# A change to a kernel

A Trainium2 kernel in Tile. Each change is traced through the code before it is run; then its result is given, and at the end why.

## The inputs

From the reference program:

~~~python
D_MODEL = 1024
BATCH = 1
SEQ = 512
DEPTH = 1
N_MEM = 256
EPS = 1e-6
ML_HEADS = 4
ML_QK_DIM = 128
ML_V_DIM = D_MODEL // ML_HEADS
ML_CHUNK = 64
ML_QK_W = ML_HEADS * ML_QK_DIM
ML_V_W = ML_HEADS * ML_V_DIM
FX_HEADS = 8
FX_HEAD_DIM = D_MODEL // FX_HEADS
FX_BLOCK = 128
FX_W = FX_HEADS * FX_HEAD_DIM
XA_HEADS = 4
XA_HEAD_DIM = D_MODEL // XA_HEADS
N_GROUPS = 4
EXPERTS_PER_GROUP = 8
N_EXPERTS = N_GROUPS * EXPERTS_PER_GROUP
TOP_K = 2
D_EXPERT = D_MODEL // 2
IN_SPLITS = (ML_QK_W, ML_QK_W, ML_V_W, ML_V_W, ML_HEADS, ML_HEADS,
             FX_W, FX_W, FX_W, FX_HEADS, D_MODEL, D_MODEL)
D_IN = 2 * ML_QK_W + 2 * ML_V_W + 2 * ML_HEADS + 3 * FX_W + FX_HEADS + 2 * D_MODEL
kernel_name = 'hybrid_mlstm_fox_hmoe_block'
_drawn_inputs = setup_inputs
def setup_inputs(seed: int = 0) -> dict:
    key = jax.random.key(seed)
    ks = jax.random.split(key, 32)
    f32 = jnp.float32
    L = DEPTH
    def nrm(k, shape, scale):
        return jax.random.normal(k, shape, f32) * scale
    def gain(k, shape):
        return 1.0 + 0.05 * jax.random.normal(k, shape, f32)
    return {
        'x': nrm(ks[0], (BATCH, SEQ, D_MODEL), 1.0),
        'mem': nrm(ks[1], (BATCH, N_MEM, D_MODEL), 1.0),
        'g_mix': gain(ks[2], (L, D_MODEL)),
        'w_in': nrm(ks[3], (L, D_MODEL, D_IN), D_MODEL ** -0.5),
        'b_ml_i': nrm(ks[4], (L, ML_HEADS), 0.1),
        'b_ml_f': jnp.linspace(3.0, 6.0, ML_HEADS, dtype=f32) + nrm(ks[5], (L, ML_HEADS), 0.1),
        'b_fx_f': jnp.linspace(1.0, 5.0, FX_HEADS, dtype=f32) + nrm(ks[6], (L, FX_HEADS), 0.1),
        'b_gate_ml': nrm(ks[7], (L, D_MODEL), 0.02),
        'b_gate_fx': nrm(ks[8], (L, D_MODEL), 0.02),
        'g_ml_head': gain(ks[9], (L, ML_V_W)),
        'w_proj_ml': nrm(ks[10], (L, ML_V_W, D_MODEL), ML_V_W ** -0.5),
        'w_proj_fx': nrm(ks[11], (L, FX_W, D_MODEL), FX_W ** -0.5),
        'w_out': nrm(ks[12], (L, D_MODEL, D_MODEL), D_MODEL ** -0.5),
        'g_xq': gain(ks[13], (L, D_MODEL)),
        'g_xmem': gain(ks[14], (L, D_MODEL)),
        'w_xq': nrm(ks[15], (L, D_MODEL, D_MODEL), D_MODEL ** -0.5),
        'w_xkv': nrm(ks[16], (L, D_MODEL, 2 * D_MODEL), D_MODEL ** -0.5),
        'w_xo': nrm(ks[17], (L, D_MODEL, D_MODEL), D_MODEL ** -0.5),
        'g_moe': gain(ks[18], (L, D_MODEL)),
        'w_rg': nrm(ks[19], (L, D_MODEL, N_GROUPS), D_MODEL ** -0.5),
        'b_rg': nrm(ks[20], (L, N_GROUPS), 0.01),
        'w_re': nrm(ks[21], (L, D_MODEL, N_EXPERTS), D_MODEL ** -0.5),
        'b_re': nrm(ks[22], (L, N_EXPERTS), 0.01),
        'w_gate': nrm(ks[23], (L, N_EXPERTS, D_MODEL, D_EXPERT), D_MODEL ** -0.5),
        'w_up': nrm(ks[24], (L, N_EXPERTS, D_MODEL, D_EXPERT), D_MODEL ** -0.5),
        'w_down': nrm(ks[25], (L, N_EXPERTS, D_EXPERT, D_MODEL), D_EXPERT ** -0.5),
        'g_final': gain(ks[26], (D_MODEL,)),
    }
def setup_inputs(seed=0):
    import zlib
    import numpy as np
    out = dict(_drawn_inputs(seed))
    spreads = {}
    factors = {'b_ml_i': 64.0,
     'b_gate_ml': 5.953,
     'b_gate_fx': 6.421,
     'g_xq': 3.392,
     'g_xmem': 4.158,
     'b_rg': 39.07,
     'b_re': 34.312,
     'g_moe': 3.833}
    for name, (base, spread) in spreads.items():
        noise = np.random.default_rng([zlib.crc32(name.encode()), seed]).standard_normal(out[name].shape)
        drawn = base * np.exp(spread * noise) if base else spread * noise
        out[name] = jnp.asarray(drawn.astype(out[name].dtype))
    for name, factor in factors.items():
        out[name] = (out[name] * factor).astype(out[name].dtype)
    return out
~~~

## The kernel

This version passes the check below. Parts that the changes do not touch are left out, as marked.

~~~python
from contextlib import ExitStack
import numpy as np
import concourse.bass as bass
import concourse.tile as tile
from concourse import bacc, bass_utils, mybir
from concourse.masks import make_identity
F32 = mybir.dt.float32
F32R = mybir.dt.float32r
BF = mybir.dt.bfloat16
F16 = mybir.dt.float16
I32 = mybir.dt.int32
U32 = mybir.dt.uint32
AF = mybir.ActivationFunctionType
OP = mybir.AluOpType
AX = mybir.AxisListType
PSUM = bass.MemoryType.PSUM
P = 128
T = 512
NB = T // P
D = 1024
KB = D // P
EPS = 1e-6
XS = 1024.0
FAR = 1.0e6
BIG = 1.0e30
ML_H, ML_DK, ML_DV = 4, 128, 256
FX_H, FX_D = 8, 128
XA_H, XA_D = 4, 256
N_MEM = 256
NG, EPG, NE = 4, 8, 32
DE = 512
CAP = 64
# ... lines 33 to 38 stand in the diff
C_FXQ, C_FXK, C_FXV = 3080, 4104, 5128
C_GML, C_GFX = 6160, 7184
class Ctx:
    pass
def emit(ctx, tc, a):
    nc = tc.nc
    V, S, G, TE, SP = nc.vector, nc.scalar, nc.gpsimd, nc.tensor, nc.sync
    consts = ctx.enter_context(tc.tile_pool(name="consts", bufs=1))
    dram = ctx.enter_context(tc.tile_pool(name="dram", bufs=1, space=bass.MemoryType.DRAM))
    accp = ctx.enter_context(tc.tile_pool(name="accp", bufs=4, space=PSUM))
    attp = ctx.enter_context(tc.tile_pool(name="attp", bufs=2, space=PSUM))
    small = ctx.enter_context(tc.tile_pool(name="small", bufs=8))
    def acc():
        return accp.tile([P, 512], F32, name="acc", tag="acc")
    def pss():
        return attp.tile([P, 512], F32, name="pss", tag="s")
    def pso():
        return attp.tile([P, 512], F32, name="pso", tag="o")
    def left(name, bufs=1):
        return tc.tile_pool(name=name, bufs=bufs, side="left", reuse_waits="tile")
    def right(name, bufs=1):
        return tc.tile_pool(name=name, bufs=bufs, side="right", reuse_waits="tile")
    ident = consts.tile([P, P], F32, name="ident")
    make_identity(nc, ident)
# ... lines 63 to 71 left out
    def rpow(v, n=1, p=P):
        r = small.tile([P, n], F32, name="rpow", tag="rpow")
        G.tensor_tensor(r[:p], v, mhalf[:p, 0:1].to_broadcast([p, n]), op=OP.pow)
        return r
    def mm3(out, ah, al, bh, bl, start, stop, **kw):
        TE.matmul(out, ah, bh, start=start, stop=False, **kw)
        TE.matmul(out, ah, bl, start=False, stop=False, **kw)
        TE.matmul(out, al, bh, start=False, stop=stop, **kw)
    wp = None
    wx = []
    def load_w(src, k0, nk, c0, n):
# ... lines 83 to 85 left out
        pool, nb = (wx[1], 3) if i == 0 else (wp, 3)
        raw = pool.tile([P, 1024], F32, name="wraw", tag="wraw", bufs=nb)
        SP.dma_start(raw.rearrange("p (j n) -> p j n", j=nk),
                     src[k0 * P:(k0 + nk) * P, c0:c0 + n].rearrange("(j p) n -> p j n", p=P))
        if i == 3:
            h = wx[1].tile([P, 1024], F32R, name="wh", tag="wraw", bufs=3)
            l = wx[1].tile([P, 1024], F32R, name="wl", tag="wraw", bufs=3)
        else:
            h = wp.tile([P, 1024], F32R, name="wh", tag="wh", bufs=2)
            l = wp.tile([P, 1024], F32R, name="wl", tag="wl", bufs=2)
# ... lines 96 to 99 left out
        for _ in g:
            pass
    def proj_cols_g(src, c0, hh, hl, ntok, evac):
        ps = [acc(), acc()]
        for k0 in range(0, KB, 4):
            wh, wl = load_w(src, k0, 4, c0, 256)
# ... lines 106 to 113 left out
    def proj_cols(*args):
        drain(proj_cols_g(*args))
    class Rows:
        def __init__(self, src, c0, hh, hl, nb, evac):
            self.a = src, c0, hh, hl, nb, evac
            self.ps = [acc() for _ in range(nb // 2)]
        def load(self, k0):
            return load_w(self.a[0], k0, 4, self.a[1], 256)
        def block(self, k0, w, tb):
            _, _, hh, hl, _, _ = self.a
# ... lines 124 to 130 left out
        def half(self, k0):
            w = self.load(k0)
            for tb in range(self.a[4]):
                yield from self.block(k0, w, tb)
# ... lines 135 to 143 left out
    def proj_rows(*args):
        r = Rows(*args)
        drain(r.half(0))
        drain(r.half(4))
        r.done()
    def split(h, l, src, scale=None):
        if scale is None:
            S.activation(h, src, AF.Copy)
            V.tensor_sub(l, src, h.bitcast(F32))
        else:
            S.activation(h, src, AF.Copy, scale=scale)
            V.scalar_tensor_tensor(l, src, scale, h.bitcast(F32), op0=OP.mult, op1=OP.subtract)
    def rstd_of(src, pool, n=D):
        junk = pool.tile([P, n], F32, name="junk", tag="junk")
        ss = small.tile([P, 1], F32, name="ss", tag="ss")
        S.activation(junk, src, AF.Square, accum_out=ss)
# ... lines 160 to 162 left out
    def bcast_vec(pool, src, name, q=G):
# ... lines 164 to 166 left out
    def norm_t(src, gb, pool, hh, hl, tb):
# ... lines 168 to 170 left out
        for j0 in range(0, KB, 4):
            pt = pss()
# ... lines 173 to 178 left out
    wp = ctx.enter_context(left("wp"))
# ... lines 180 to 187 left out
    with left("px") as px:
        xts = []
        for tb in range(NB):
            xts.append(px.tile([P, D], F32, name="xt", tag="xt", bufs=4))
# ... lines 192 to 194 left out
        for tb in range(NB):
# ... lines 196 to 202 left out
    def transpose_rows(dst, rows, n):
        pt = pss()
# ... lines 205 to 210 left out
    def gates():
        with left("pg") as pg:
            ps = acc()
# ... lines 214 to 229 left out
            mr = pg.tile([4, T], F32, name="mr")
# ... lines 231 to 240 left out
        return (yp.tile([P, T], F32R, name="yh", tag="yh"), yp.tile([P, T], F32R, name="yl", tag="yl"))
    s_at = ExitStack()
    at = s_at.enter_context(left("at"))
# ... lines 244 to 252 left out
    def qk_evac(store, scale=None):
# ... lines 254 to 293 left out
    def ml_head(hd, q, k, v, th):
        bc = bc_row(hd)
        ph, pl = ptile()
# ... lines 297 to 312 left out
        for tb in range(NB):
# ... lines 314 to 332 left out
        for c in range(2):
            pt = pso()
# ... lines 335 to 349 left out
    def fx_head(hd, q, k, v, v0):
        bc = bc_row(4 + hd)
        ph, pl = ptile()
        for tb in range(NB):
            n = (tb + 1) * P
            s = pss()
            nm = max(n, 256)
# ... lines 357 to 369 left out
            pt = pso()
# ... lines 371 to 393 left out
    def gate_proj(c, cg, wname, y, bcol, done):
        th = [None, None]
        yh = [y[k][0] for k in range(KB)]
        yl = [y[k][1] for k in range(KB)]
        def eg(i, ps):
            nb = 2 * c + i
# ... lines 400 to 406 left out
        V.scalar_tensor_tensor(A[nb], th, 1.0, ps, op0=OP.add, op1=OP.mult)
# ... lines 408 to 418 left out
    X1 = [X1a[:, tb] for tb in range(NB)]
    for tb in range(NB):
# ... lines 421 to 426 left out
        V.scalar_tensor_tensor(th, th, 1.0, ps, op0=OP.add, op1=OP.mult)
# ... lines 428 to 456 left out
    for c in range(4):
        rw = resid_rows(a["w_out"], [m[0] for m in MG], [m[1] for m in MG], c)
        if c < 3:
            drain(rw.half(0))
            drain(rw.half(4))
# ... lines 462 to 467 left out
    rt_ = router_consts(ctx, nc, a, left, colsv[:, 24:32])
# ... lines 469 to 474 left out
        for tb in range(NB):
            norm_t(X1[tb], gxq, xq, XH, XL, tb)
    for c in range(4):
        def ek(i, ps, c=c):
# ... lines 479 to 481 left out
        def ev(b, n, ps, c=c):
# ... lines 483 to 489 left out
    with right("xa") as xa, tc.manual_schedule(engines={mybir.EngineType.PE}):
        PTX = [(xa.tile([P, 2, T], F32R, name=f"pxh{i}"), xa.tile([P, 2, T], F32R, name=f"pxl{i}"))
# ... lines 492 to 499 left out
        def xa_head(hd, qs, fill):
            ph, pl = PTX[hd % 2]
            pts = [pso(), pso()]
            ws = {}
            def scores(tb):
                ts = slice(tb * P, (tb + 1) * P)
                s = pss()
                for i in range(2):
                    kt = KT[2 * hd + i]
                    mm3(s[:, :N_MEM], qs[i][0][:, ts], qs[i][1][:, ts], kt[0], kt[1], i == 0, i == 1)
                mx = small.tile([P, 1], F32, name="mx", tag="mx")
                V.reduce_max(mx, s[:, :N_MEM], axis=AX.X)
                V.tensor_scalar(mx, mx, -sc, None, op0=OP.mult)
                sm = small.tile([P, 1], F32, name="sm", tag="sm")
                w = xa.tile([P, N_MEM], F32, name="xw", tag="xw", bufs=3)
                S.activation(w, s[:, :N_MEM], AF.Exp, bias=mx[:, 0:1], scale=sc, accum_out=sm)
                V.reciprocal(sm, sm)
                V.tensor_scalar(w, w, sm[:, 0:1], None, op0=OP.mult)
                ws[tb] = w
            def turn(tb):
                for m in range(2):
                    TE.transpose(pts[m][:, tb * P:(tb + 1) * P], ws[tb][:, m * P:(m + 1) * P], ident)
# ... lines 522 to 533 left out
            for m in range(2):
                split(ph[:, m], pl[:, m], pts[m])
            fill(99)
            for c in range(2):
                o = pss()
                cs = slice(hd * 256 + c * P, hd * 256 + (c + 1) * P)
                for m in range(2):
                    mm3(o, VM[0][:, m, cs], VM[1][:, m, cs], ph[:, m], pl[:, m], m == 0, m == 1)
                split(OT[2 * hd + c][0], OT[2 * hd + c][1], o)
        qs = []
        drain(q_proj(0, qs))
        rows_o = []
        for hd in range(XA_H):
# ... lines 547 to 549 left out
            else:
                def first_halves():
                    for c in range(2):
                        rows_o.append(resid_rows(a["w_xo"], oth, otl, c))
                        yield from rows_o[c].half(0)
                g, per = first_halves(), 2
            def fill(n, g=g, per=per):
                for _ in range(n * per):
                    if next(g, "end") == "end":
                        return
            xa_head(hd, qs, fill)
            qs = nq
        for rw in rows_o:
            drain(rw.half(4))
            rw.done()
# ... lines 565 to 583 stand in the diff
            for _ in range(n):
                if next(g, "end") == "end":
                    return
        for w in ROUT.split():
            if w[0] == "w":
                go(fill[int(w[1])], int(w[2:] or 99))
            elif w[0] == "N":
                with tc.issue_after(router[-1].after_v):
                    router["N"](int(w[1]))
# ... lines 593 to 599 stand in the diff
    rc = c.pool = ctx.enter_context(left("rc"))
    c.gsc = rc.tile([P, KB], F32, name="gsc")
    V.tensor_scalar(c.gsc, gcol, 1.0 / XS, None, op0=OP.mult)
    c.wr = rc.tile([P, KB, NR], F32, name="wr")
    SP.dma_start(c.wr, a["w_r"])
    V.tensor_mul(c.wr, c.wr, c.gsc[:, :, None].to_broadcast([P, KB, NR]))
    c.br = rc.tile([P, NR], F32, name="br")
    G.dma_start(c.br, a["b_r"].to_broadcast([P, NR]))
    c.iot = rc.tile([P, T], F32, name="iot")
    G.iota(c.iot, pattern=[[1, T]], base=0, channel_multiplier=0, allow_small_or_imprecise_dtypes=True)
    c.iot64 = rc.tile([P, P], F32, name="iot64")
    G.iota(c.iot64.rearrange("p (a b) -> p a b", a=2), pattern=[[0, 2], [1, 64]], base=0, channel_multiplier=0,
           allow_small_or_imprecise_dtypes=True)
    c.tokn = rc.tile([P, NB], F32, name="tokn")
    G.iota(c.tokn, pattern=[[P, NB]], base=-2 * T, channel_multiplier=1, allow_small_or_imprecise_dtypes=True)
# ... lines 615 to 617 left out
    c.before = rc.tile([P, P], BF, name="before")
    G.affine_select(c.before, c.onesb, pattern=[[1, P]], compare_op=OP.is_gt, fill=0.0, base=0,
                    channel_multiplier=-1)
    c.Eb = rc.tile([P, NB, 2, NE], BF, name="eb")
    c.Ab = rc.tile([P, NB, NE], BF, name="ab")
    c.rk = rc.tile([P, NB, 2], F32, name="rk")
    c.R = rc.tile([P, NB, 2, P], F16, name="R")
    c.wf = rc.tile([P, NB, 2], F32, name="wf")
    c.gs = rc.tile([P, NB], F32, name="gs")
    c.dv = rc.tile([P, NB], F32, name="dv")
    c.pts = []
    c.code = rc.tile([P, NB, NE], F32, name="code")
    c.G0 = rc.tile([P, NB, P], F16, name="G0")
    c.GA = rc.tile([P, NB, P], F16, name="GA")
# ... lines 632 to 666 stand in the diff
        if not tTs:
            tTs.append(mraw.tile([P, 2, KB, P], F32, name="rsc", tag="mw", bufs=NRAW))
        tT = tTs[0][:, tb % 2]
        for j0 in range(0, KB, 4):
            pt = pss()
            for j in range(4):
                TE.transpose(pt[:, j * P:(j + 1) * P], X2[tb][:, j0 + j::KB], ident)
            ptv = pt.rearrange("p (j t) -> p j t", j=4)
            if j0 == 0:
                S.activation(tT[:, j0:j0 + 4], ptv, AF.Copy)
            else:
                V.tensor_copy(tT[:, j0:j0 + 4], ptv)
        ss = small.tile([P, 1], F32, name="ss", tag="ss")
        S.activation(c.XN[:, 0, tb].bitcast(BF), X2[tb], AF.Square, accum_out=ss)
        v = small.tile([P, 1], F32, name="vv", tag="vv")
        V.tensor_scalar(v, ss, 1.0 / (D * XS * XS), EPS / (XS * XS), op0=OP.mult, op1=OP.add)
        sq[tb] = rpow(v)
    def parts(tb):
        xh, xl = (c.XN[:, i, tb].rearrange("p (j q) -> p q j", j=KB) for i in range(2))
        xv = X2[tb].rearrange("p (q j) -> p q j", j=KB)
        c.after_s = S.activation(xh, xv, AF.Copy, scale=sq[tb][:, 0:1]).ins
        V.scalar_tensor_tensor(xl, xv, sq[tb][:, 0:1], xh, op0=OP.mult, op1=OP.subtract)
    def logits(tb):
# ... lines 690 to 692 left out
        lp = pso()
        for k in range(KB):
            TE.matmul(lp[:, :NR], tTs[0][:, i, k], c.wr[:, k], start=k == 0, stop=k == KB - 1)
        V.scalar_tensor_tensor(lgs[h][:, i], lp[:, :NR], sq[tb][:, 0:1], c.br, op0=OP.mult, op1=OP.add)
    def choose(h):
        lg, bs = lgs[h], slice(2 * h, 2 * h + 2)
# ... lines 699 to 707 left out
        V.tensor_tensor(oh, iot[:, None, :NG].to_broadcast([P, 2, NG]), gi.to_broadcast([P, 2, NG]), op=OP.is_equal)
        ex = rc.tile([P, 2, NG, EPG], F32, name="ex", tag="ex", bufs=1)
        V.tensor_mul(ex, lg[:, :, 8:].rearrange("p i (g e) -> p i g e", g=NG),
                     oh[:, :, :, None].to_broadcast([P, 2, NG, EPG]))
        es = rc.tile([P, 2, EPG], F32, name="es", tag="es", bufs=1)
        V.reduce_sum(es, ex.rearrange("p i g e -> p i e g"), axis=AX.X)
        for i in range(2):
            V.max(m8[:, i, 1], es[:, i])
        for i in range(2):
            V.max_index(i8[:, i, 1], m8[:, i, 1], es[:, i])
        idf = ids[h] = rc.tile([P, 2, 2], F32, name="idf", tag="idf", bufs=2)
        V.tensor_copy(idf, i8[:, :, 1, 0:2])
        V.scalar_tensor_tensor(idf, gi.to_broadcast([P, 2, 2]), float(EPG), idf, op0=OP.mult, op1=OP.add)
        V.tensor_tensor(Eb[:, bs], iot[:, None, None, :NE].to_broadcast([P, 2, 2, NE]),
                        idf[:, :, :, None].to_broadcast([P, 2, 2, NE]), op=OP.is_equal)
        V.tensor_add(Ab[:, bs], Eb[:, bs, 0], Eb[:, bs, 1])
    def place(h):
        bs, idf = slice(2 * h, 2 * h + 2), ids[h]
        pr = pso()
        for i in range(2):
            tb = 2 * h + i
            for t2 in range(tb + 1):
                TE.matmul(pr[:, i * NE:(i + 1) * NE], c.before if t2 == tb else c.onesb, Ab[:, t2],
                          start=t2 == 0, stop=t2 == tb)
        jk = rc.tile([P, 2, 2, NE], F32, name="jk", tag="jk", bufs=1)
        V.tensor_mul(jk, Eb[:, bs], pr[:, :2 * NE].rearrange("p (i e) -> p i e", i=2)[:, :, None, :]
                     .to_broadcast([P, 2, 2, NE]))
        V.reduce_sum(rk[:, bs], jk, axis=AX.X)
        cd = rc.tile([P, 2, 2], F32, name="cd", tag="cd", bufs=1)
        V.tensor_scalar(cd, rk[:, bs], CAP - 0.5, FAR, op0=OP.is_gt, op1=OP.mult)
        V.tensor_add(cd, cd, rk[:, bs])
        V.scalar_tensor_tensor(cd, idf, float(CAP), cd, op0=OP.mult, op1=OP.add)
        for tb in (2 * h, 2 * h + 1):
            c.after_v = c.hits(c.G0, c.GA, cd[:, tb % 2], tb)
    def numbers(h):
        bs = slice(2 * h, 2 * h + 2)
        jk = rc.tile([P, 2, 2, NE], F32, name="jk", tag="jk", bufs=1)
        rf = small.tile([P, 2, 2], F32, name="rf", tag="rf")
        V.tensor_scalar(rf, rk[:, bs], -FAR, None, op0=OP.add)
        V.tensor_mul(jk, Eb[:, bs], rf[:, :, :, None].to_broadcast([P, 2, 2, NE]))
        V.scalar_tensor_tensor(c.code[:, bs], jk[:, :, 0], FAR, jk[:, :, 1], op0=OP.add, op1=OP.add)
        Vj = rc.tile([P, 2, 2, NE], F16, name="Vj", tag="Vj", bufs=1)
        V.tensor_tensor(c.R[:, bs], c.iot64[:, None, None, :].to_broadcast([P, 2, 2, P]),
                        rk[:, bs, :, None].to_broadcast([P, 2, 2, P]), op=OP.is_equal)
        if not slots:
            slots.append(acc())
        for i in range(2):
            tb = 2 * h + i
            V.tensor_scalar(Vj[:, i], Eb[:, tb], c.tokn[:, tb:tb + 1], None, op0=OP.mult)
            for j in range(2):
                TE.matmul(slots[0][:, :NE], c.R[:, tb, j], Vj[:, i, j], start=(tb == 0 and j == 0),
                          stop=(tb == NB - 1 and j == 1))
            ngm = small.tile([P, 2], F32, name="ngm", tag="ngm")
            S.activation(ngm, m8s[h][:, i, :, 0], AF.Copy, scale=-1.0)
            ge = rc.tile([P, NG], F32, name="ge", tag="ge", bufs=1)
            gl_ = S.activation(ge, lgs[h][:, i, :NG], AF.Exp, bias=ngm[:, 0:1], accum_out=c.gs[:, tb:tb + 1])
            last = S.activation(c.dv[:, tb:tb + 1], m8s[h][:, i, 1, 1:2], AF.Exp, bias=ngm[:, 1:2])
        if h:
            warm = small.tile([P, 1], F32, name="warm", tag="warm")
            with tc.issue_after(gl_.ins), tc.issue_after(last.ins):
                S.activation(warm, c.gs[:, 0:1], AF.Silu)
            for i in range(2):
                rw = slice(i * 64, i * 64 + 64)
                V.tensor_scalar(tokf[rw], slots[0][rw, i:NE:2], 2.0 * T, None, op0=OP.add)
    def first(h):
        if not c.pts:
            c.pts += [pss(), pss()]
        for g, pt in enumerate(c.pts):
            for i in range(4):
                for j in range(4):
                    tb, k = 2 * h + i // 2, 4 * g + j
                    TE.matmul(pt[:, j * P:(j + 1) * P], c.XN[:, i % 2, tb, k * P:(k + 1) * P], c.G0[:, tb],
# ... lines 780 to 789 stand in the diff
    wf, onesb = c.wf, c.onesb
    sg = ctx.enter_context(left("sg"))
    gfin = sg.tile([P, D], F32, name="gfin")
    G.dma_start(gfin, a["g_final"].to_broadcast([P, D]))
    def weights():
        wpt = c.wparts
        dn = sg.tile([P, NB], F32, name="dn")
        V.scalar_tensor_tensor(dn, c.dv, 1.0, c.gs, op0=OP.add, op1=OP.mult)
        V.reciprocal(wf[:, :, 0], dn)
        V.tensor_mul(wf[:, :, 1], wf[:, :, 0], c.dv)
        rem = sg.tile([P, NB, 2], F32, name="rem")
        V.tensor_copy(wpt[:, :, :, 0], wf)
        V.tensor_sub(rem, wf, wpt[:, :, :, 0])
        V.tensor_copy(wpt[:, :, :, 1], rem)
        V.tensor_sub(rem, rem, wpt[:, :, :, 1])
        V.tensor_copy(wpt[:, :, :, 2], rem)
        pw = pss()
        for tb in range(NB):
            for j in range(2):
                Vw = sg.tile([P, 3, NE], BF, name="Vw", tag="Vw", bufs=1)
                V.tensor_mul(Vw, Eb[:, tb, j][:, None, :].to_broadcast([P, 3, NE]),
                             wpt[:, tb, j, :, None].to_broadcast([P, 3, NE]))
                TE.matmul(pw[:, :3 * NE], c.R[:, tb, j], Vw.rearrange("p a e -> p (a e)"),
                          start=tb + j == 0, stop=tb + j == NB)
        pwv = pw[:, :3 * NE].rearrange("p (v a b) -> p v a b", v=3, b=2)
        for h in range(2):
            r = slice(h * 64, h * 64 + 64)
            V.tensor_copy(wsl[r], pwv[r, 2, :, h])
            V.tensor_add(wsl[r], wsl[r], pwv[r, 1, :, h])
            V.tensor_add(wsl[r], wsl[r], pwv[r, 0, :, h])
    def counts():
        pc = pss()
        for tb in range(NB):
            TE.matmul(pc[:, :NE], onesb, Ab[:, tb], start=tb == 0, stop=tb == NB - 1)
        cnt = sg.tile([P, NE], F32, name="cnt")
        V.tensor_copy(cnt, pc[:, :NE])
        nt = sg.tile([P, NE], F32, name="nt")
        V.tensor_scalar(nt, cnt, CAP + 0.5, None, op0=OP.is_gt)
        for k in range(2, T // CAP):
            V.scalar_tensor_tensor(nt, cnt, k * CAP + 0.5, nt, op0=OP.is_gt, op1=OP.add)
        inc = sg.tile([P, NE], F32, name="inc")
        V.memset(cnt, 0.0)
        V.tensor_tensor_scan(inc, nt, cnt, 0.0, OP.add, OP.add)
# ... lines 833 to 855 stand in the diff
        for tb in range(NB):
            for i in range(2):
                e = 2 * p + i
# ... lines 859 to 918 stand in the diff
        for n in range(2):
            c = slice(n * 512, (n + 1) * 512)
            S.activation(yh[:k, c], o[n][:k], AF.Copy, scale=wcol)
            V.scalar_tensor_tensor(yl[:k, c], o[n][:k], wcol, yh[:k, c].bitcast(F32), op0=OP.mult, op1=OP.subtract)
        return yh, yl
    def places(tokcol, k=P):
# ... lines 925 to 1000 stand in the diff
    with tc.If(n_ov > 0):
        with left("ov") as ov:
            ocode = ov.tile([P, NB, 2], F32, name="ocode")
            base = ov.tile([P, NE], F32, name="base")
            V.tensor_sub(base, inc, nt)
            pv, pv2 = acc(), acc()
            for tb in range(NB):
                for j in range(2):
                    jk = ov.tile([P, NE], F32, name="ojk", tag="ojk", bufs=2)
                    bs = small.tile([P, 1], F32, name="obs", tag="obs")
                    V.scalar_tensor_tensor(jk, base, 1.0, Eb[:, tb, j], op0=OP.mult, op1=OP.mult, accum_out=bs)
                    r1 = rk[:, tb, j:j + 1]
                    q = small.tile([P, 1], F32, name="oq", tag="oq")
                    V.tensor_scalar(q, r1, CAP - 0.5, None, op0=OP.is_gt)
                    for k in range(2, T // CAP):
                        V.scalar_tensor_tensor(q, r1, k * CAP - 0.5, q, op0=OP.is_gt, op1=OP.add)
                    rr = small.tile([P, 1], F32, name="orr", tag="orr")
                    V.scalar_tensor_tensor(rr, q, -float(CAP), r1, op0=OP.mult, op1=OP.add)
                    ok = small.tile([P, 1], F32, name="ook", tag="ook")
                    V.tensor_scalar(ok, q, 0.5, None, op0=OP.is_gt)
                    n1 = small.tile([P, 1], F32, name="on1", tag="on1")
                    V.scalar_tensor_tensor(n1, q, -1.0, bs, op0=OP.add, op1=OP.add)
                    oc = ocode[:, tb, j:j + 1]
                    V.tensor_scalar(oc, ok, -FAR, FAR - CAP, op0=OP.mult, op1=OP.add)
                    V.tensor_add(oc, oc, r1)
                    V.scalar_tensor_tensor(oc, bs, float(CAP), oc, op0=OP.mult, op1=OP.add)
# ... lines 1027 to 1029 left out
                    V.tensor_scalar(N1, iot[:, :MAXOV], n1[:, 0:1], ok[:, 0:1], op0=OP.is_equal, op1=OP.mult)
                    Vj = ov.tile([P, 4, MAXOV], BF, name="oV", tag="oV", bufs=2)
                    V.tensor_mul(Vj[:, 0:3], N1[:, None, :].to_broadcast([P, 3, MAXOV]),
                                 c.wparts[:, tb, j, :, None].to_broadcast([P, 3, MAXOV]))
                    Tn = ov.tile([P, MAXOV], F16, name="oT", tag="oT", bufs=2)
                    V.tensor_scalar(Tn, N1, c.tokn[:, tb:tb + 1], None, op0=OP.mult)
                    first, last = tb + j == 0, tb + j == NB
                    TE.matmul(pv[:, :3 * MAXOV], R, Vj[:, 0:3].rearrange("p a e -> p (a e)"), start=first, stop=last)
                    TE.matmul(pv2[:, :MAXOV], R, Tn, start=first, stop=last)
            s5 = ov.tile([P, 4, MAXOV], F32, name="s5")
            V.tensor_copy(s5[:, 0:3], pv[:, :3 * MAXOV].rearrange("p (a e) -> p a e", a=3))
            V.tensor_scalar(s5[:, 3], pv2[:, :MAXOV], 2.0 * T, None, op0=OP.add)
            V.tensor_add(s5[:, 2], s5[:, 2], s5[:, 1])
            V.tensor_add(s5[:, 2], s5[:, 2], s5[:, 0])
            SP.dma_start(ov_d[0], s5[0:CAP, 3])
            SP.dma_start(ov_d[1], s5[0:CAP, 2])
            le = ov.tile([P, MAXOV, NE], BF, name="ole")
            V.tensor_tensor(le, inc[:, None, :].to_broadcast([P, MAXOV, NE]),
                            iot[:, :MAXOV, None].to_broadcast([P, MAXOV, NE]), op=OP.is_le)
            ef = ov.tile([P, MAXOV], F32, name="oef")
            V.reduce_sum(ef, le, axis=AX.X)
            V.tensor_scalar(ef, ef, float(NE - 1), None, op0=OP.min)
            ei = ov.tile([P, MAXOV], I32, name="oei")
            V.tensor_copy(ei, ef)
# ... lines 1054 to 1074 stand in the diff
        junk = wp.tile([P, D], F32, name="fj", tag="wh", bufs=2)
        S.activation(junk, X2[tb], AF.Square, accum_out=ss[:, tb:tb + 1])
        v = small.tile([P, 1], F32, name="vv", tag="vv")
        G.tensor_scalar(v, ss[:, tb:tb + 1], 1.0 / D, EPS, op0=OP.mult, op1=OP.add)
        r = rpow(v)
        V.scalar_tensor_tensor(X2[tb], X2[tb], r[:, 0:1], gfin, op0=OP.mult, op1=OP.mult)
        SP.dma_start(a["out"][tb * P:(tb + 1) * P, :], X2[tb])
_NAMES = ["x", "mem", "g_mix", "w_in", "w_gates", "gbias", "vecs", "w_proj_ml", "w_proj_fx",
          "w_out", "g_xq", "g_xmem", "w_xq", "w_xkv", "w_xo", "w_r", "b_r", "w_gate", "w_up",
          "w_down", "g_final"]
def kernel(x, mem, g_mix, w_in, b_ml_i, b_ml_f, b_fx_f, b_gate_ml, b_gate_fx, g_ml_head, w_proj_ml,
           w_proj_fx, w_out, g_xq, g_xmem, w_xq, w_xkv, w_xo, g_moe, w_rg, b_rg, w_re, b_re, w_gate,
           w_up, w_down, g_final):
# ... lines 1088 to 1090 left out
    wg = np.zeros((D, 36), np.float32)
# ... lines 1092 to 1098 left out
    wr = np.concatenate([f(w_rg)[0], np.zeros((D, 8 - NG), np.float32), f(w_re)[0]], axis=1)
    arrs = {
# ... lines 1101 to 1108 left out
        "w_gate": f(w_gate)[0], "w_up": f(w_up)[0], "w_down": f(w_down)[0],
# ... lines 1110 to 1114 left out
    for n in _NAMES:
        aps[n] = nc.dram_tensor(n, arrs[n].shape, F32, kind="ExternalInput").ap()
    aps["out"] = nc.dram_tensor("out", (T, D), F32, kind="ExternalOutput").ap()
    with tile.TileContext(nc, schedule_with_timeline_sim=True) as tc, ExitStack() as ctx:
        emit(ctx, tc, aps)
    r = bass_utils.run_bass_kernel_spmd(nc, [arrs], core_ids=[0])
    return np.asarray(r.results[0]["out"]).reshape(1, T, D)
~~~

## The check

Each version is built for the chip and then run in the instruction-level simulator with its race detector on. The run must end, and the outputs must be finite and agree with the reference within bounds. A version can fail by a data race, a semaphore race, a deadlock, NaN or inf, wrong values, a read of memory that it has not written, or a refusal by the build. The simulator fills memory that was never written with NaN and refuses most reads of bytes that still belong to an earlier tile. Tile gives a tile its slot at its first write; tiles of one tag take their slots in the order in which the code first writes them, while other ready work may be reordered; a deadlock over slots is found when the kernel is built.

## Change 1, to the kernel above

~~~diff
--- before.py
+++ after.py
@@ -33,6 +33,8 @@
 NPAIR = NE // 2
 MAXOV = 16
 NRAW = 10
+RING = "m m m m m m m m m h l r r m".split()
+NAHEAD = 11
 ROUT = "w0 w1 T0 w2 T1 w34 L0 T2 w3 L1 T3 C0 X0 X1 L2 L3 C1 K0 X2 X3 K1 G0 G1 N0 N1"
 NR = 8 + NE
 C_MLQ, C_MLK, C_MLV, C_MLO = 0, 512, 1024, 2048
@@ -565,19 +567,14 @@
     r2.close()
     mraw = ctx.enter_context(right("mraw"))
     wx[:] = [0, s_ot.enter_context(left("wx"))]
-    router, experts, load_expert = moe(ctx, tc, a, X1, dram, small, acc, pss, pso, left, ident, rpow, wp, rt_, mraw)
+    router, experts = moe(ctx, tc, a, X1, dram, small, acc, pss, pso, left, right, ident, rpow, wp, rt_, mraw)
     rw = resid_rows(a["w_xo"], oth, otl, 2)
     drain(rw.half(0))
     drain(rw.half(4))
     rw.done()
     rw = resid_rows(a["w_xo"], oth, otl, 3)
     rw.loads()
-    load_expert(0, halves=(0, 1, 2, 3))
-    for h, k in ((0, 1), (1, 0), (1, 1)):
-        load_expert(1, halves=(h,), lent=lambda: wp.tile([P, 1024], F32, name="wlent", tag="wraw", bufs=3), only=(k,))
-    load_expert(1, halves=(2, 3))
-    load_expert(0, halves=(4, 5))
-    load_expert(1, halves=(4,))
+    experts.load(NAHEAD)
     with tc.manual_schedule(engines={mybir.EngineType.PE}):
         fill = [rw.of_block(tb) for tb in range(NB)]
         def go(g, n=99):
@@ -593,7 +590,7 @@
             else:
                 router[w[0]](int(w[1]))
     s_ot.close()
-    experts()
+    experts.run()
 def router_consts(ctx, nc, a, left, gcol):
     V, S, G, TE, SP = nc.vector, nc.scalar, nc.gpsimd, nc.tensor, nc.sync
     c = Ctx()
@@ -632,35 +629,16 @@
     c.tokf = rc.tile([P, NPAIR], F32, name="tokf")
     c.wsl = rc.tile([P, NPAIR], F32, name="wsl")
     return c
-def moe(ctx, tc, a, X2, dram, small, acc, pss, pso, left, ident, rpow, wp, c, mraw):
+def moe(ctx, tc, a, X2, dram, small, acc, pss, pso, left, right, ident, rpow, wp, c, mraw):
     nc = tc.nc
     V, S, G, TE, SP = nc.vector, nc.scalar, nc.gpsimd, nc.tensor, nc.sync
     rc, iot, Eb, Ab, rk, tokf, wsl = c.pool, c.iot, c.Eb, c.Ab, c.rk, c.tokf, c.wsl
     c.XN = mraw.tile([P, 2, NB, D], F16, name="xn16", tag="xn16", bufs=1)
-    ahead = {}
     def hits(out, tmp, code, tb, n=P):
         V.tensor_scalar(tmp[:, tb, :n], iot[:, :n], code[:, 0:1], None, op0=OP.is_equal)
         return V.scalar_tensor_tensor(out[:, tb, :n], iot[:, :n], code[:, 1:2], tmp[:, tb, :n],
                                         op0=OP.is_equal, op1=OP.add).ins
     c.hits = hits
-    def load_expert(e, dyn=False, halves=range(6), lent=None, only=(0, 1)):
-        qs = {} if dyn else ahead.setdefault(e, {})
-        for h in halves:
-            nm, j, w = (("w_gate", KB, DE), ("w_up", KB, DE), ("w_down", 4, D))[h // 2]
-            src = a[nm][bass.ds(e, 1)].rearrange("e (p j) n -> p (e j) n", j=j) if dyn else \
-                a[nm][e].rearrange("(p j) n -> p j n", j=j)
-            r = j // 4
-            todo = [k for k in only if 2 * h + k not in qs]
-            if lent:
-                t = lent().rearrange("p (r n) -> p r n", r=r)
-            elif todo:
-                t = mraw.tile([P, 2 * r, w], F32, name="mw", tag="mw", bufs=NRAW)
-            if todo:
-                r0 = (2 * h + todo[0]) % 4 * r
-                SP.dma_start(t, src[:, r0:r0 + len(todo) * r])
-            for k in todo:
-                qs[2 * h + k] = t if lent else t[:, k * r:(k + 1) * r]
-        return qs
     slots, tTs = [], []
     sq, lgs, m8s, ids = {}, {}, {}, {}
     def turn(tb):
@@ -780,10 +758,57 @@
                               start=h + i + j == 0, stop=h == 1 and i + j == 6, skip_group_check=True)
     router = dict(G=first, T=turn, X=parts, L=logits, C=choose, K=place, N=numbers)
     router[-1] = c
-    def experts():
-        run_experts(ctx, tc, a, X2, dram, small, acc, pss, pso, left, ident, rpow, wp, c, load_expert)
-    return router, experts, load_expert
-def run_experts(ctx, tc, a, X2, dram, small, acc, pss, pso, left, ident, rpow, wp, c, load_expert):
+    experts = Experts(ctx, tc, a, X2, dram, small, acc, pss, pso, left, right, ident, rpow, wp, c, mraw)
+    return router, experts
+class Experts:
+    def __init__(self, *args):
+        self.args = args
+        (self.ctx, self.tc, self.a, _, _, _, _, _, _, _, self.right, _, _, self.wp, _, self.mraw) = args
+        self.mr2 = None
+        self.got = {}
+        self.order = []
+        for p in range(NPAIR):
+            e0, e1 = 2 * p, 2 * p + 1
+            for w0, w1 in ((0, 1), (1, 0)):
+                for h in range(2):
+                    self.order += [(e0, w0, h), (e1, w1, h)]
+                if w0 == 0 and p:
+                    self.order += self.downs(p - 1)
+        self.order += self.downs(NPAIR - 1)
+        self.n = 0
+    @staticmethod
+    def downs(p):
+        return [(e, 2, h) for h in range(2) for e in (2 * p, 2 * p + 1)]
+    def source(self, e, w, dyn=False):
+        nm, j = (("w_gate", KB), ("w_up", KB), ("w_down", 4))[w]
+        if dyn:
+            return self.a[nm][bass.ds(e, 1)].rearrange("e (p j) n -> p (e j) n", j=j)
+        return self.a[nm][e].rearrange("(p j) n -> p j n", j=j)
+    def piece(self, src, w, h, kind):
+        r, n = ((4, DE), (4, DE), (2, D))[w]
+        src = src[:, h * r:(h + 1) * r]
+        if kind in "mr":
+            pool, nb = (self.mraw, NRAW) if kind == "m" else (self.mr2, 2)
+            t = pool.tile([P, r, n], F32, name="mw", tag="mw", bufs=nb)
+            self.tc.nc.sync.dma_start(t, src)
+            return [t[:, k] for k in range(r)]
+        rows = []
+        for i in range(2):
+            t = self.wp.tile([P, r // 2, n], F32, name="mw" + kind, tag="w" + kind, bufs=2)
+            self.tc.nc.sync.dma_start(t, src[:, i * (r // 2):(i + 1) * (r // 2)])
+            rows += [t[:, k] for k in range(r // 2)]
+        return rows
+    def load(self, n):
+        for self.n in range(self.n, min(n, len(self.order))):
+            e, w, h = self.order[self.n]
+            self.got[e, w, h] = self.piece(self.source(e, w), w, h, RING[self.n % len(RING)])
+            self.n += 1
+    def rows(self, e, w):
+        return [*self.got[e, w, 0], *self.got[e, w, 1]]
+    def run(self):
+        self.mr2 = self.ctx.enter_context(self.right("mr2"))
+        run_experts(self, *self.args)
+def run_experts(ex, ctx, tc, a, X2, dram, small, acc, pss, pso, left, right, ident, rpow, wp, c, mraw):
     nc = tc.nc
     V, S, G, TE, SP = nc.vector, nc.scalar, nc.gpsimd, nc.tensor, nc.sync
     iot, iot64, Eb, Ab, rk, tokf, wsl = c.iot, c.iot64, c.Eb, c.Ab, c.rk, c.tokf, c.wsl
@@ -833,23 +858,16 @@
         nov = sg.tile([P, 1], I32, name="nov")
         V.tensor_copy(nov, inc[:, NE - 1:NE])
         return nt, inc, nov
-    def stationary(G_, j0, n=P, pt=None):
-        st = sg.tile([P, 4 * (n // CAP) * P], F32R, name="st", tag="st", bufs=3)
-        st = st.rearrange("p (k e m) -> p k e m", k=4, m=P)
+    def stationary(G_, g, n=P, pt=None):
+        st = sg.tile([P, 4, n], F32, name="st", tag="st", bufs=4)
         if pt is None:
             pt = pss()
             for j in range(4):
                 for i in range(2 * NB):
-                    TE.matmul(pt[:, j * P:j * P + n], c.XN[:, i % 2, i // 2, (j0 + j) * P:(j0 + j + 1) * P],
+                    TE.matmul(pt[:, j * n:(j + 1) * n], c.XN[:, i % 2, i // 2, (4 * g + j) * P:(4 * g + j + 1) * P],
                               G_[:, i // 2, :n], start=i == 0, stop=i == 2 * NB - 1)
-        for j in range(4):
-            src = pt[:, j * P:j * P + n].rearrange("p (e t) -> p e t", t=CAP)
-            S.activation(st[:, j, :, 0:64], src, AF.Copy, scale=c.gsc[:, j0 + j:j0 + j + 1])
-        for j in range(4):
-            src = pt[:, j * P:j * P + n].rearrange("p (e t) -> p e t", t=CAP)
-            g = c.gsc[:, j0 + j:j0 + j + 1]
-            V.scalar_tensor_tensor(st[:, j, :, 64:128], src, g, st[:, j, :, 0:64].bitcast(F32),
-                                   op0=OP.mult, op1=OP.subtract)
+        V.tensor_mul(st, pt[:, :4 * n].rearrange("p (j t) -> p j t", j=4),
+                     c.gsc[:, 4 * g:4 * g + 4, None].to_broadcast([P, 4, n]))
         return st
     def slots_of(p):
         G_ = sg.tile([P, NB, P], F16, name="G", tag="G", bufs=2)
@@ -859,60 +877,36 @@
                 G.tensor_scalar(G_[:, tb, i * 64:i * 64 + 64], iot[:, :64], c.code[:, tb, e:e + 1], None,
                                 op0=OP.is_equal)
         return G_
-    step_no = [0]
-    def split_w(w):
-        step_no[0] += 1
-        pool, t = ((wp, ""), (sg, "2"))[step_no[0] % 2]
-        h = pool.tile([P, 2, DE], F32R, name="wh", tag="wh" + t, bufs=2)
-        l = pool.tile([P, 2, DE], F32R, name="wl", tag="wl" + t, bufs=2)
-        eng = G if step_no[0] % 4 == 0 or step_no[0] <= 3 else V
-        for i, to in ((S.activation(h, w, AF.Copy), c.after_s), (eng.tensor_sub(l, w, h.bitcast(F32)), c.after_v)):
-            if step_no[0] <= 4 and i.ins.engine == to.engine:
-                tc.add_manual_dep(i.ins, to.name, mybir.DependencyInfo(
-                    mybir.DependencyClass.NoSync, mybir.DependencyReason.DATA), reason="the router first")
-        return h, l
-    def gate_up(st, x, w):
-        ps = [acc(), acc()]
-        gl = sg.tile([CAP, DE], F32, name="gl", tag="gl", bufs=1)
-        ul = sg.tile([CAP, DE], F32, name="ul", tag="ul", bufs=1)
-        for i in range(2):
-            for s in range(4):
-                h, l = split_w(w[4 * i + s])
-                for j in range(2):
-                    k = 2 * s + j
-                    lhs = st[k // 4][:, k % 4, x]
-                    TE.matmul(ps[i], lhs, h[:, j], start=k == 0, stop=False)
-                    TE.matmul(ps[i], lhs, l[:, j], start=False, stop=k == KB - 1)
-                if s == 3:
-                    y = (gl, ul)[i]
-                    S.activation(y, ps[i][64:128], AF.Copy)
-                    V.tensor_add(y, y, ps[i][0:64])
-                    if i == 0:
-                        S.activation(y, y, AF.Silu)
-                    else:
-                        V.tensor_mul(ul, ul, gl)
-                yield None
+    def half(h):
+        return slice(h * CAP, (h + 1) * CAP)
+    def gate_up(sts, ws, ps):
+        for ph in range(2):
+            for k in range(KB):
+                for h, w in enumerate(ws):
+                    i = (ph + h) % 2
+                    TE.matmul(ps[i][half(h)], sts[k // 4][:, k % 4, half(h)], w[i][k], start=k == 0, stop=k == KB - 1)
+                yield
+    def act(ps, r):
+        gl = sg.tile([P, DE], F32, name="gl", tag="gl", bufs=1)
+        ul = sg.tile([P, DE], F32, name="ul", tag="ul", bufs=1)
+        S.activation(gl[:r], ps[0][:r], AF.Silu)
+        V.tensor_mul(ul[:r], ps[1][:r], gl[:r])
+        return ul
+    def turned(ul, r):
         pt = pss()
         for j in range(4):
-            c.last_tr = TE.transpose(pt[:, j * 64:(j + 1) * 64], ul[:, j::4], ident[:64, :64]).ins
-        hT = sg.tile([P, 4, 64], F32, name="hT", tag="hT", bufs=2)
-        S.activation(hT, pt[:, :256].rearrange("p (j t) -> p j t", j=4), AF.Copy)
-        yield hT
-    def down(hT, w, o, half):
-        r = slice(half * 64, half * 64 + 64)
-        for n in range(2):
-            for j in range(4):
-                TE.matmul(o[n][r], hT[:, j], w[8 + j][:, 0, n * 512:(n + 1) * 512], start=j == 0, stop=j == 3)
+            TE.transpose(pt[:, j * r:(j + 1) * r], ul[:r, j::4], ident[:r, :r])
+        hT = sg.tile([P, 4, r], F32, name="hT", tag="hT", bufs=1)
+        S.activation(hT, pt[:, :4 * r].rearrange("p (j t) -> p j t", j=4), AF.Copy)
+        return hT
+    def down(hT, ws, o):
+        for j in range(4):
+            for x in range(2):
+                for h, w in enumerate(ws):
+                    n = (x + h) % 2
+                    TE.matmul(o[n][half(h)], hT[:, j, half(h)], w[j][:, n * 512:(n + 1) * 512],
+                              start=j == 0, stop=j == 3)
                 yield
-    def down2(hTs, ws, o):
-        def piece(k, half):
-            n, j = (k // 4 + half) % 2, k % 4
-            return TE.matmul(o[n][half * 64:half * 64 + 64], hTs[half][:, j],
-                             ws[half][8 + j][:, 0, n * 512:(n + 1) * 512], start=j == 0, stop=j == 3).ins
-        for k in range(8):
-            with tc.issue_after(piece(k, 1)):
-                piece(k, 0)
-            yield
     def weigh(o, wcol, k=P):
         yh = wp.tile([P, D], F32R, name="yh", tag="wraw", bufs=3)
         yl = wp.tile([P, D], F32R, name="yl", tag="wraw", bufs=3)
@@ -925,76 +919,60 @@
         C = sg.tile([P, T], F32R, name="C", tag="C", bufs=2)
         G.tensor_scalar(C[:k], iot[:k], tokcol, None, op0=OP.is_equal)
         return C
-    def combine(yh, yl, C, k=P, bank=pss):
+    def combine(yh, yl, C, k=P, banks=(pss, pso)):
         for tb in range(NB):
             ts = slice(tb * P, (tb + 1) * P)
             for n in range(2):
                 c = slice(n * 512, (n + 1) * 512)
-                o = bank()
+                o = banks[tb % len(banks)]()
                 TE.matmul(o, C[:k, ts], yh[:k, c], start=True, stop=False)
                 TE.matmul(o, C[:k, ts], yl[:k, c], start=False, stop=True)
                 V.tensor_add(X2[tb][:, c], X2[tb][:, c], o)
                 yield
-    def advance(g, n):
+    def advance(g, n=99):
         for _ in range(n):
-            if g is not None and next(g, "end") == "end":
+            if g is None or next(g, "end") == "end":
                 return
-    load_expert(1, halves=(0,), only=(0,), lent=lambda: sg.tile([P, 1024], F32, name="wlent", tag="st", bufs=3))
-    sts = [stationary(c.G0, 4 * g, pt=c.pts[g]) for g in range(2)]
-    o, C, dn_, cb, last = None, None, None, None, None
-    HT, DN, CB, SB = 3, (0, 0, 0, 1, 1, 2, 2, 2), ((1, 1, 1, 0, 0, 0, 0, 0), (0, 0, 1, 1, 1, 1, 1, 0)), (2, 6)
-    HTL, DNL, CBL = 1, (0, 2, 2, 2, 2, 0, 0, 0), (2, 2, 0, 0, 0, 0, 0, 4)
-    WA, CA = (0, 1, 2), (1, 0, 3)
-    hTs, wss = [None, None], [None, None]
-    for p in range(NPAIR):
-        for i in range(2):
-            e = 2 * p + i
-            ws = load_expert(e, halves=(0, 1, 2, 3))
-            if i == 1:
-                load_expert(e - 1, halves=(4, 5))
-                load_expert(e, halves=(4, 5))
-            wss[i] = ws
-            gu = gate_up(sts, i, ws)
-            if i == 0 and p + 1 < NPAIR:
+    ex.load(len(ex.order))
+    with tc.manual_schedule(engines={mybir.EngineType.PE}):
+        sts = [stationary(c.G0, g, pt=c.pts[g]) for g in range(2)]
+        before = None
+        for p in range(NPAIR):
+            es = (2 * p, 2 * p + 1)
+            ps = [acc(), acc()]
+            gu = gate_up(sts, [(ex.rows(e, 0), ex.rows(e, 1)) for e in es], ps)
+            if p + 1 < NPAIR:
                 G_ = slots_of(p + 1)
-                nst = []
-            for st_ in range(8):
-                next(gu)
-                fin = (p, i) == (NPAIR - 1, 1)
-                if st_ == (HTL if fin else HT) and last:
-                    dn_ = last()
-                    if fin:
-                        o = [pso(), pso()]
-                        dn_ = down(hTs[0], wss[0], o, 0)
-                if (p, i, st_) == WA:
-                    with tc.issue_after(c.after_v):
-                        weights()
-                if (p, i, st_) == CA:
-                    nt, inc, nov = counts()
-                if dn_:
-                    with tc.issue_after(c.last_tr):
-                        advance(dn_, (DNL if fin else DN)[st_])
-                if i == 0 and st_ == 7 and p:
-                    advance(cb, 9)
-                    cb = combine(*weigh(o, wsl[:, p - 1:p]), C)
-                advance(cb, (CBL if fin else CB[i])[st_])
-                if i == 1:
-                    if st_ in SB and p + 1 < NPAIR:
-                        nst.append(stationary(G_, 4 * SB.index(st_)))
-            def last(gu=gu, i=i, p=p, w2=list(wss)):
-                nonlocal o, C
-                hTs[i] = next(gu)
-                if i == 0:
-                    return None
-                C = places(tokf[:, p:p + 1])
-                if p == NPAIR - 1:
-                    return down(hTs[1], w2[1], o, 1)
+            C = places(tokf[:, p:p + 1])
+            advance(gu, 4)
+            cb = None
+            if before:
+                hT = turned(before[0], P)
+            advance(gu, 4)
+            if before:
                 o = [pso(), pso()]
-                return down2(list(hTs), w2, o)
-        sts = nst
-    advance(cb, 9)
-    advance(dn_, 9)
-    advance(last(), 9)
+                advance(down(hT, [ex.rows(e, 2) for e in before[1]], o))
+                cb = combine(*weigh(o, wsl[:, p - 1:p]), before[2])
+            advance(gu, 4)
+            if p == 0:
+                weights()
+            if p == 1:
+                nt, inc, nov = counts()
+            nst = []
+            if p + 1 < NPAIR:
+                nst.append(stationary(G_, 0))
+            advance(gu, 2)
+            advance(cb, 4)
+            advance(gu, 2)
+            if p + 1 < NPAIR:
+                nst.append(stationary(G_, 1))
+            advance(cb, 4)
+            before = act(ps, P), es, C
+            sts = nst
+        hT = turned(before[0], P)
+        o = [pso(), pso()]
+        advance(down(hT, [ex.rows(e, 2) for e in before[1]], o))
+        C = before[2]
     o_last = o
     n_ov = nc.values_load(nov[0:1, 0:1], min_val=0, max_val=MAXOV)
     ov_d = dram.tile([2, CAP, MAXOV], F32, name="ov_d")
@@ -1054,21 +1032,21 @@
             with tc.For_i(0, n_ov, 1) as it:
                 e = nc.values_load(ei[0:1, bass.ds(it, 1)], min_val=0, max_val=NE - 1,
                                    engines=[mybir.EngineType.SP])
-                ws = load_expert(e, True)
+                ws = [sum((ex.piece(ex.source(e, w, True), w, h, "m") for h in range(2)), []) for w in range(3)]
                 tk = ov.tile([CAP, 2], F32, name="otk", tag="otk", bufs=2)
                 SP.dma_start(tk[:, 0:1], ov_d[0, :, bass.ds(it, 1)])
                 SP.dma_start(tk[:, 1:2], ov_d[1, :, bass.ds(it, 1)])
                 for tb in range(NB):
                     c.hits(c.G0, c.GA, ocode[:, tb], tb, CAP)
                 V.tensor_scalar(ocode, ocode, -float(CAP), None, op0=OP.add)
-                gu = gate_up([stationary(c.G0, j0, CAP) for j0 in (0, 4)], 0, ws)
-                for _ in range(8):
-                    next(gu)
+                ps = [acc(), acc()]
+                advance(gate_up([stationary(c.G0, g, CAP) for g in range(2)], [ws[:2]], ps))
+                hT = turned(act(ps, CAP), CAP)
                 o = [acc(), acc()]
-                advance(down(next(gu), ws, o, 0), 9)
+                advance(down(hT, [ws[2]], o))
                 yy = weigh(o, tk[:, 1:2], CAP)
-                advance(combine(*yy, places(tk[:, 0:1], CAP), CAP), 9)
-    cb = combine(*weigh(o_last, wsl[:, NPAIR - 1:NPAIR]), C, bank=acc)
+                advance(combine(*yy, places(tk[:, 0:1], CAP), CAP, (pss,)))
+    cb = combine(*weigh(o_last, wsl[:, NPAIR - 1:NPAIR]), C, banks=(acc,))
     ss = small.tile([P, NB], F32, name="fss", tag="fss")
     for tb in range(NB):
         advance(cb, 2)
~~~

### Trace

1. Hunks in order.
- Constants: `RING` has nine m, then h, l, r, r, m, which is 14 entries. `NAHEAD = 11`.
- emit: `moe` takes `right`, and `experts.load(NAHEAD)` replaces the lent and partial loads. `experts.run()` follows `s_ot.close()`.
- moe: `load_expert` goes away and class `Experts` arrives, with pieces in tags mw (mraw, mr2), wh and wl (wp).
- run_experts: `stationary` gives F32 [P,4,n], tag st, bufs 4. `split_w` is gone, gate_up multiplies F32 pairs, act and turned are new, and down is rewritten.
- The main loop runs under a manual PE schedule.
- Overflow loop: pieces of kind "m", `banks=(pss,)`. The tail uses `banks=(acc,)`.

2. Names and argument order. The tuple passed is ctx, tc, a, X2, dram, small, acc, pss, pso, left, right, ident, rpow, wp, c, mraw: 16 items. The unpack has ctx, tc, a, seven blanks (X2 to left), right, two blanks (ident, rpow), wp, one blank (c), mraw, also 16. `run_experts(self, *self.args)` matches its signature with `ex` in front. No name is misbound.

3. Does `for self.n in range(self.n, ...)` with `self.n += 1` in the body skip pieces? The range is built once, and each trip overwrites self.n. First call: 0..10, leaving 11. Second call: range(11,192), leaving 192. Each index is visited once. Indices 0..8 are m, 9 is h, 10 is l. Index 11 is the first r, and it comes after `self.mr2 = ...` in `run`, so `self.mr2.tile` never meets None.

4. Piece sizes. Gate or up: [P,4,512] F32 = 8 KiB. Down: [P,2,1024] = 8 KiB. Kinds h and l: two tiles of 4 KiB, and tags wh and wl have bufs 2 at 4 KiB already. The rsc tile is 2*8*128*4 = 8 KiB. Space: sg loses wh2 and wl2 (16 KiB), st goes from 12 to 8 KiB, and hT stays 2 KiB. That is 20 KiB off against 16 KiB for mr2, which opens after wx closes. While the router runs, no new pool is open. Space closes.

5. Slot deadlock in mw? Nine m pieces are written first, and rsc takes the tenth slot in `turn`. The eleventh mw tile is index 13. It needs one freed slot, and that of rsc, done after L3, is free before gate_up of pair 0 frees any. Indices 14..21 take the slots of 0..7, and index 22 needs index 8's slot. Index 27 needs index 13's slot. So for its slot each load after index 13 waits only on something at least 13 pieces older.

6. Does the PE consume in load order? Pair 0 loads (0,gate,0),(1,up,0),(0,gate,1),(1,up,1), then (0,up,0),(1,gate,0),(0,up,1),(1,gate,1). gate_up with ph=0 takes `w[0]` for h=0 and `w[1]` for h=1, k 0..7, and ph=1 the swap. These agree. Pair 1: indices 8..11 feed gu's first eight yields, 12..15 are downs(0), consumed by `advance(down(...))` right there, and 16..19 are the second phase. Middle pairs repeat this. The last: downs(15) are 188..191, consumed after the loop. SP's FIFO of blocked loads therefore never needs a later matmul to free an earlier slot.

7. Can index 9 or 10 block the router? The second wh tile may wait for the last residual weight split in wp, which `fill` consumes in w0..w3. The residual loads come before `experts.load` in code, from `rw.loads()`. The load counter's lines are left out. No router step traced after `experts.load` prints an SP transfer, so a blocked SP does not starve the blocks that free it.

8. Manual PE order against PSUM slots (acc 4, s 2, o 2). Both `c.pts` leave through the two stationary tensor_muls before turned, weights or stationary needs an s bank. For p≥1: gu 4, turned (s), gu 4, down (two o), gu 4, at p=1 counts (s), stationary (s), gu 2, combine tb0 in s and tb1 in o, gu 2, stationary (s), combine tb2 and tb3; the last pair has no stationary. The o banks free after weigh, and combine needs weigh's result anyway. gu gets 4+4+4+2+2 = 16 yields, all of it. cb gets 4+4 = 8. No closed circle arises.

9. Single-buffered SBUF tiles. ul of p-1 is read by turned(p-1), traced before act(p). hT is read by down before the next turned. C with bufs 2 holds C(p) and C(p-1), since combine of C(p-2) ended an iteration earlier. st with bufs 4 holds sts and nst. yh and yl with three wraw slots: yl(p) waits for combine(p-1), already issued. All close.

10. Accumulation flags. At k=0 of phase 0, `ps[0][0:64]` and `ps[1][64:128]` start. At phase 1, `ps[1][0:64]` and `ps[0][64:128]` start. The Trainium skill's PSUM page says a first matmul clears the bank only on the 32-partition quadrants it writes. 0-63 and 64-127 share no quadrant, so phase 1's start leaves the finished half alone. down interleaves four groups over two banks and two halves, with the same separation, and its j=0 starts hit four distinct (bank, half) pairs. Contraction is over all 128 rows in each, so the row-tile collision has no case here.

11. Index mapping. XN stores chunk j, row q, as feature q*8+j. stationary chunk 4g+k%4 gives feature p*8+k, and the weight view "(p j) n" gives row p*8+k in `w[i][k]`. h=1 covers k=4..7 through `src[:, 4:8]`. For down, `ul[:r, j::4]` gives hidden p*4+j, and `w[j]` is row p*4+j. gsc columns 4g..4g+3 fit. Values hold.

12. Operand legality. The stationary tensor_mul has one PSUM input and an F32 SBUF output. act: Silu reads PSUM on ScalarE, and `tensor_mul(ul, ps[1], gl)` again has one PSUM input. The gate_up and down matmuls are F32 with F32, N=512, one bank. In `[:r]` with r=64, ident is sliced [:64,:64]. No GpSimd operand touches PSUM. F32 products replace the high and low splitting, so precision does not drop.

13. Overflow. `ws` is three lists of 8, 8 and 4 rows. gate_up with one pair uses h=0 only: ph 0 fills ps[0], ph 1 fills ps[1]. st is [P,4,64], and PSUM columns j*64 match the read of `4*n`. Six m pieces fit in ten slots. ps and o take four acc. o_last keeps both o banks, hence `banks=(pss,)`, and pso is never asked for. The tail weighs o_last after the If and uses acc. C's second slot serves the loop.

14. Definitions before use: wsl is written in weights() at p=0 and first read by weigh at p=1. nov comes from counts() at p=1, before values_load. tokf comes from numbers(1), traced before run. c.last_tr is gone together with every reader.

15. Weighing. No fault follows from the printed lines. The riskiest new access is the up-front tracing of all 181 remaining loads into shared slots under a fixed PE order, and it is closed by `self.order`, which matches gate_up and down piece for piece. Some risk remains in the left-out load_w counter and the allocator. The forecast is a pass.

Verdict before the run: it passes the check (chance of passing: 87 in 100).

### Result

The version passed the check. It also gave the right result on a Trainium2 chip.

## Why change 1 passed

A near version deadlocked:

~~~text
DeadlockException: Deadlock detected!
Tile pso_11505 (needed by I-11071, BassTileConditionalBlock from kernel.py::979) is waiting for a slot of tag 'o' of pool 'attp' (bufs=2); all of that tag's slots are held by pso_11037, pso_11038.
If the tiles on a line above must be live at the same time, raise bufs= for their tag or give some of them another tag.
  line 1096, in kernel: with tile.TileContext(nc, schedule_with_timeline_sim=True) as tc, ExitStack() as ctx:
~~~

From that version to this one:

~~~diff
--- before.py
+++ after.py
@@ -1046,5 +1046,5 @@
                 advance(down(hT, [ws[2]], o))
                 yy = weigh(o, tk[:, 1:2], CAP)
-                advance(combine(*yy, places(tk[:, 0:1], CAP), CAP))
+                advance(combine(*yy, places(tk[:, 0:1], CAP), CAP, (pss,)))
     cb = combine(*weigh(o_last, wsl[:, NPAIR - 1:NPAIR]), C, banks=(acc,))
     ss = small.tile([P, NB], F32, name="fss", tag="fss")
~~~

The easiest place to break is the overflow loop. After the main loop, `o = [pso(), pso()]` takes both slots of tag o, and `o_last = o` keeps them until `weigh(o_last, ...)`, which is traced after the `tc.If(n_ov > 0)` block. Nothing inside the block may therefore ask for tag o.

The new default `banks=(pss, pso)` in `combine`, indexed by `banks[tb % len(banks)]`, asks for `pso` at tb=1. The explicit `(pss,)` in the overflow call keeps every combine bank in tag s. The two `o` banks of the overflow expert come from `acc`, and the tail uses `banks=(acc,)`.

The near version differs only in lacking that argument. Its message says a pso tile needed by a conditional block waits for tag 'o' of bufs=2, held by pso_11037 and pso_11038. These are likely the two `o_last` banks, whose reader comes only after the block. The deciding rule comes from the message and from `bufs=2` in the code: a third live tile of the tag has no slot. In the earlier kernel `bank=pss` was the default, which protected this call.

The trace in hindsight. The forecast was right. Step 13 decided it: "o_last keeps both o banks, hence `banks=(pss,)`, and pso is never asked for", exactly what the near version lacks. Step 15 ranked the shared load slots as riskiest instead, and the near run's message does not name those.

Recounted: 128 gate and up pieces plus 64 downs give 192, so 181 remain after 11. Space is 20 KiB off against 16 KiB. Index 13 takes the rsc slot, 22 takes 8's, 27 takes 13's.

The pass settles the doubts of steps 4, 5 and 7 about space and slots. Step 7 rested in part on the left-out lines of `load_w`.

To carry over. When a helper's default PSUM tag changes, check each call made while another tile of that tag is still to be read, above all calls inside a conditional block whose reader stands after it.
